# A change to a kernel

A Trainium2 kernel in raw Bass. Each change is traced through the code before it is run; then its result is given, and at the end why.

## The inputs

From the reference program:

~~~python
D_MODEL = 1024
BATCH = 1
SEQ = 512
DEPTH = 2
N_META = 16
GRID_W = 64
Q_BLOCK = 128
HEAD_DIM = 64
A_HEADS = D_MODEL // 256
A_VDIM = 2 * HEAD_DIM
B_HEADS = D_MODEL // 128
B_KV_HEADS = 2
C_HEADS = D_MODEL // 64
C_KV_HEADS = 2
WINDOW = 128
D_FF = 4 * D_MODEL
REL_BUCKETS = 32
REL_MAX_DIST = 128
REL_HEADS = A_HEADS + C_HEADS
ROPE_THETA = 10000.0
ROPE_AXIS_DIM = HEAD_DIM // 2
EPS = 1e-6
NEG_INF = -1e30
N_EVEN = (DEPTH + 1) // 2
N_ODD = DEPTH // 2
A_Q = A_HEADS * 2 * HEAD_DIM
A_K = A_HEADS * 2 * HEAD_DIM
A_V = A_HEADS * A_VDIM
B_Q = B_HEADS * HEAD_DIM
B_K = B_KV_HEADS * HEAD_DIM
B_V = B_KV_HEADS * HEAD_DIM
EVEN_SPLITS = (A_Q, A_Q + A_K, A_Q + A_K + A_V, A_Q + A_K + A_V + B_Q, A_Q + A_K + A_V + B_Q + B_K)
EVEN_IN = A_Q + A_K + A_V + B_Q + B_K + B_V
EVEN_MIX = A_HEADS * A_VDIM + B_HEADS * HEAD_DIM
C_Q = C_HEADS * HEAD_DIM
C_K = C_KV_HEADS * HEAD_DIM
ODD_SPLITS = (C_Q, C_Q + C_K)
ODD_IN = C_Q + 2 * C_K
ODD_MIX = C_HEADS * HEAD_DIM
def setup_inputs(seed=0):
    out = dict(first_inputs(seed))
    for name, value in second_inputs(seed + 1).items():
        if name != "x":
            out[name + "_2"] = value
    return out
def setup_inputs(seed=0):
    import zlib
    import numpy as np
    out = dict(_drawn_inputs(seed))
    spreads = {}
    factors = {'qk_norm': 8.0,
     'sinks': 8.0,
     'g_mix_2': 3.339,
     'a_re_2': 200.0,
     'a_im_2': 77.696,
     'log_dt_2': 95.704,
     'b_re_2': 148.32,
     'b_im_2': 155.528,
     'c_re_2': 154.752,
     'c_im_2': 137.104,
     'g_ffn_2': 3.1}
    for name, (base, spread) in spreads.items():
        noise = np.random.default_rng([zlib.crc32(name.encode()), seed]).standard_normal(out[name].shape)
        drawn = base * np.exp(spread * noise) if base else spread * noise
        out[name] = __import__('jax').numpy.asarray(drawn.astype(out[name].dtype))
    for name, factor in factors.items():
        out[name] = (out[name] * factor).astype(out[name].dtype)
    return out
~~~

## The kernel

This version passes the check below. Parts that the changes do not touch are left out, as marked.

~~~python
from contextlib import ExitStack, contextmanager
import math
import numpy as np
import concourse.bass as bass
from concourse import mybir
F32 = mybir.dt.float32
F32R = mybir.dt.float32r
I32 = mybir.dt.int32
ALU = mybir.AluOpType
ACT = mybir.ActivationFunctionType
AX_X = mybir.AxisListType.X
ds = bass.ds
P = 128
D_MODEL = 1024
SEQ = 512
N_META = 16
LEN = SEQ + N_META
# ... lines 18 to 28 left out
P1, P2, P5, P6, P3, P4, P7 = range(7)
ON_POOL = (P3, P4)
# ... lines 31 to 50 left out
SUPER = 8
# ... lines 52 to 89 left out
class Tally:
    def __init__(self, eng, sems, split=False):
        self.split = split
        self.eng, self.sems, self.n, self.i, self.per = eng, sems, {}, None, {}
    def at(self, name, back=0):
# ... lines 95 to 111 left out
    def loop(self, turns, per):
        before = dict(self.n)
# ... lines 114 to 120 left out
        for name in set(before) | set(self.n):
            grown = self.n.get(name, 0) - before.get(name, 0)
# ... lines 123 to 132 left out
class Projection:
# ... lines 134 to 143 left out
    def run(self, T, emit):
        for n in range(self.peel):
            emit(n * self.body, self.body)
        at = self.peel * self.body
# ... lines 148 to 153 left out
        elif self.turns == 1:
# ... lines 155 to 158 left out
class Quad:
    def __init__(self, g, before, loaded):
        self.g, self.before = g, before
        self.part, self.n = divmod(2 * g, DT)
        self.first, self.last = g % (DT // 2) == 0, g % (DT // 2) == DT // 2 - 1
        if before:
            old = before.block
            self.block = {"B22": old["B11"], "B12": old["T1"], "B11": old["T2"], "B21": old["B22"],
                          "T2": old["T3"], "T3": old["T4"]}
        else:
            self.block = {"B22": 0, "B12": 1, "B11": 2, "B21": 3, "T2": 4, "T3": 5}
        self.block["T1"], self.block["T4"] = self.block["B12"], self.block["B21"]
        for role in ("B22", "B12", "B11", "B21"):
            loaded[self.block[role]] += 16
        self.loaded = {role: loaded[self.block[role]] for role in ("B22", "B12", "B11", "B21")}
        self.sum = {role: 4 * g + n for n, role in enumerate(("T3", "T1", "T2", "T4"), 1)}
        own = [i for i in range(7) if i not in ON_POOL]
# ... lines 176 to 181 stand in the diff
    out, loaded = [], [0] * 6
    for g in range(N_PARTS * DT // 2):
        out.append(Quad(g, out[-1] if out else None, loaded))
    return out
class Begun:
    def __init__(self):
        self.b = self.part = None
        self.done = []
def transposed_blocks_program(nc, a, out):
# ... lines 191 to 233 left out
    for m in range(DT):
        MID += [("gate_ssm", m, 0), ("glu_a", m, 0), ("glu_b", m, 0)]
        mid_step += [[(w_in_2, GATE_COL + D_MODEL + m * P, 0, 8, "hn2")],
                     [(w_glu_a, m * P, 0, 4, "y2", w_glu_b)], []]
# ... lines 238 to 242 left out
    SPREAD_AT, at = {}, 0
    for n in (5, 6, 7):
        for kind, count in (("gate_ssm", 2), ("glu_a", 1), ("glu_b", 1)):
# ... lines 246 to 266 left out
    ctx = ExitStack()
    with ctx:
        def sb(stack, name, shape, dt=F32):
            return stack.enter_context(nc.sbuf_tensor(name, shape, dt))[tuple(slice(None) for _ in shape)]
        h = sb(ctx, "h", [P, DT, LEN])
        raw = sb(ctx, "raw", [P, 4, 8, P])
        w_hi = sb(ctx, "w_hi", [P, 2, 8, P], F32R)
        w_lo = sb(ctx, "w_lo", [P, 2, 8, P], F32R)
        ident = sb(ctx, "ident", [P, P])
        ones = sb(ctx, "ones", [P, P])
        blockones = sb(ctx, "blockones", [P, P])
        gains = sb(ctx, "gains", [P, 80])
        small = sb(ctx, "small", [P, 8])
        sumsq = sb(ctx, "sumsq", [P, LEN])
        rstd = sb(ctx, "rstd", [P, LEN])
        with ExitStack() as s:
            third_lo = sb(s, "third_lo", [P, PART_PAIRS, P], F32R)
        sq = sb(ctx, "sq", [P, 2, LEN])
        stat = sb(ctx, "stat", [P, RING, 8])
        sink8 = sb(ctx, "sink8", [P, 16])
        freq = sb(ctx, "freq", [32, 2])
        d_chunk = sb(ctx, "d_chunk", [P, 32])
        a_pow = sb(ctx, "a_pow", [P, 2, 16, SUPER])
        sb(ctx, "align", [P, 64])
# ... lines 291 to 301 left out
        sb(ctx, "hn_space", [P, 2 * DT * LEN])
# ... lines 303 to 424 left out
            ffn_lo = sb(s, "ffn_lo", [P, FFN_TILES, SEQ], F32R)
            hid_2 = sb(s, "hid_2", [P, 2, 3, SEQ])
            p_in = sb(s, "p_in", [P, 4, 256])
            p_hi = sb(s, "p_hi", [P, 2, SEQ], F32R)
            p_lo = sb(s, "p_lo", [P, 2, SEQ], F32R)
        with ExitStack() as s:
            out_t = sb(s, "out_t", [P, DT, SEQ])
            out_sb = sb(s, "out_sb", [P, 4, D_MODEL])
        acc = [ctx.enter_context(nc.psum_tensor(f"acc{b}", [P, 2, 512], F32))[:, :, :] for b in range(2)]
        both = ctx.enter_context(nc.psum_tensor("tps", [P, 2, 512], F32))[:, :, :]
        tps = [both[:, b, :] for b in range(2)]
        ops_ = [ctx.enter_context(nc.psum_tensor(f"ops{b}", [P, 512], F32))[:, :] for b in range(2)]
        bias_d = nc.dram_tensor("bias_d", [20, N_REL], F32).ap()
        band_d = nc.dram_tensor("band_d", [20, 512], F32).ap()
        bias_a_d = nc.dram_tensor("bias_a_d", [4, P, BIAS_W], F32).ap()
        bands_d = nc.dram_tensor("bands_d", [16, P, 5 * P], F32).ap()
        lead_d = nc.dram_tensor("lead_d", [P, 2 * 16 * N_META], F32).ap()
        ends_d = nc.dram_tensor("ends_d", [2, P, 16 * P], F32).ap()
        ca_d = nc.dram_tensor("ca_d", [2, P, 16 * P], F32).ap()
        kern_d = nc.dram_tensor("kern_d", [2 * P, 512], F32).ap()
        u_d = nc.dram_tensor("u_d", [512, SEQ], F32).ap()
        sems = {n: ctx.enter_context(nc.semaphore(n)) for n in (
# ... lines 447 to 451 left out
            "t_full0", "t_full1", "t_stored0", "t_stored1",
            "o_full0", "o_full1", "o_stored0", "o_stored1",
# ... lines 454 to 457 left out
            "weight_sum", "product_hi", "product_lo", "product_lo_pool", "product", "product_kept",
# ... lines 459 to 468 left out
            "values", "result", "result_last", "gate_full", "last_square", "rstd_tok", "out_act", "out_part", "out_dve", "done")}
        block = ctx.enter_context(nc.Block())
        rstd_tok = stat[:, 0, 0:4]
        no_sums = stat[:, 1, 0:2]
        LATE = (DT - 1) * P
# ... lines 474 to 481 left out
        flat_t = both.rearrange("p f n -> p (f n)")
# ... lines 483 to 486 left out
        SRC = {"hn": (hn_hi, hn_lo, LEN), "mix": None, "mid": (mid_hi, mid_lo, LEN), "hn2": (hr_hi, hr_lo, SEQ), "hq": (hn_hi, hn_lo, SEQ), "mr": (mr_hi, mr_lo, SEQ),
               "attn2": (att_hi, att_lo, SEQ), "y2": (y_hi, y_lo, SEQ), "mixed": (mixed_hi, mixed_lo, SEQ),
# ... lines 489 to 621 left out
        C_PAIRS, WINDOWS, at = [], [], 0
# ... lines 623 to 651 left out
        def bc(t, n):
            return bass.AP(t.tensor, t.offset, [list(x) for x in t.ap] + [[0, n]])
# ... lines 654 to 662 left out
        def result(T, kind=""):
# ... lines 664 to 666 left out
        def others(T, kind=""):
# ... lines 668 to 672 left out
        def _(sp):
# ... lines 674 to 731 left out
            def spread_bands(n):
                hs, at, w = 4 * (n // 2), (0, 3 * P)[n % 2], (3 * P, 2 * P)[n % 2]
                load(bands_d[hs:hs + 4, :, at:at + w],
                     bass.AP(band_d.tensor, band_d.offset + (4 + hs) * 512 + (P - 1, 2 * P - 1)[n % 2],
# ... lines 736 to 747 left out
            def spread_lead(x):
                q0 = (N_META + P, N_META)[x]
                load(lead_d.rearrange("q (x h m) -> x h q m", x=2, h=16)[x],
                     bass.AP(bias_d.tensor, bias_d.offset + 4 * N_REL + REL - q0, [[N_REL, 16], [-1, P], [1, N_META]]),
# ... lines 752 to 776 left out
            def load_blocks(q):
                old = q.before
                for role in ("B22", "B12", "B11", "B21"):
                    if old and role == "B22":
                        sp.wait_ge(sems["product_lo"], old.low[P1])
                        sp.wait_ge(sems["weight_sum"], old.sum["T1"])
                    elif old and role == "B12":
                        sp.wait_ge(sems["product_lo"], old.low[P5])
                        sp.wait_ge(sems["weight_sum"], old.sum["T2"])
                    elif old and role == "B11":
                        sp.wait_ge(sems["product_lo"], old.low[P6])
                        sp.wait_ge(sems["weight_sum"], old.sum["T4"])
                    elif old:
                        sp.wait_ge(sems["product_lo_pool"], old.low[P3])
# ... lines 791 to 834 left out
        def _(pool):
# ... lines 836 to 889 left out
            def product_low(q, i):
                hi, lo = weights_of(q, i)
                pool.wait_ge(sems["product_hi"], q.done(i))
# ... lines 893 to 904 left out
        def _(pe):
# ... lines 906 to 931 left out
            def unit_in_parts(width, pieces):
                x_hi, x_lo = hn_hi, hn_lo
                spans = [(0, 0, 0, SEQ)] if width == SEQ else [(0, LEAD, 0, HALF), (1, 512, HALF, HALF)]
                banks, got = [], []
# ... lines 936 to 949 left out
            def unit_ahead(src, parts, wait_for):
# ... lines 951 to 953 left out
                def part_of(n):
# ... lines 955 to 959 left out
                    for x, k in parts[n]:
# ... lines 961 to 963 left out
                        begun.done.append((x, k))
# ... lines 965 to 1000 left out
            def unit(b, kt, k0, src, first, last, ready=None, again=False, ahead=None, begun=None):
# ... lines 1002 to 1005 left out
                elif begun:
# ... lines 1007 to 1017 left out
                for k in range(kt):
# ... lines 1019 to 1022 left out
                    for x, (at, c, n) in enumerate(spans):
                        out = flat[b][:, at:at + n]
                        s0, s1 = first and k == 0 and not begun, last and k == kt - 1
                        if begun and (x, k) in begun.done:
# ... lines 1027 to 1032 left out
            def project(pj, source=None, ready=None, after_first=None, after={}, after_tile=None, ahead=(), begun=None):
                if ready:
                    T.saw(*ready)
                at_first, ahead = [ready, after_first, begun], list(ahead)
                def emit(m0, n):
                    for m in range(n):
                        for t, tl in enumerate(pj.step):
                            b = at_first[2].b if at_first[2] else open_()
                            k = 0
                            if not tl:
                                _, _, _, kt, src, _ = before[0]
                                close(unit(b, kt, 0, SRC[src], True, True, again=True), b)
                            before = tl
# ... lines 1046 to 1069 left out
            def stats(second, n=DT):
                T.saw("sumsq", n + 1)
                pe.wait_ge(sems["sumsq"], T.at("sumsq"))
                for _, x, n in [(0, real(sumsq), SEQ)] if second else spans1(sumsq):
                    b = open_("o_")
                    close(mm(ops_[b][:, 0:n], ones[:], x, start=True, stop=True), b, "o_")
            def transposes(kind, pairs):
                b = open_(kind)
                for out, x, k in pairs:
                    t = (tps if kind == "t_" else ops_)[b]
                    ins = nc.tensor.transpose(out(t), x, ident[k:k + x.shape[0], k:k + x.shape[0]])
                close(ins, b, kind)
            def attend(pairs, metaT, fill, drain):
# ... lines 1083 to 1110 left out
                def turn_halves(columns):
                    for n, x in enumerate(columns):
                        for r in range(2):
                            rows = slice(64 * r, 64 * r + 64)
                            ins = nc.tensor.transpose(tps[r][0:x.shape[1], 64 * n:64 * n + 64], x[rows, :],
                                                      ident[rows, rows])
                    return ins
                def turn(s):
                    p = pairs[s]
                    if s == 0:
                        for kind in ("t_stored0", "t_stored1"):
# ... lines 1122 to 1142 left out
                    _, which, to = p.turned_metas(ops_[p.b])
                    if p.joint:
                        both_heads = probs_1[0:p.nq, (s + LAG) % RING].rearrange("p o n -> p (o n)")
                        ins = nc.tensor.transpose(to[:, 0, :], both_heads[:, SEQ:SEQ + 2 * N_META], unit)
                    else:
                        for o in heads:
                            ins = nc.tensor.transpose(to[:, o - which.start, :],
                                                      probs_1[0:p.nq, (s + LAG) % RING, o, p.meta:p.meta + N_META], unit)
                    for a, to in p.carried(ops_[p.b]):
                        ins = nc.tensor.transpose(to, a.dest, ident[:])
                    ins.then_inc(sems["p_full"], T.up("p_full"))
                def values(s):
# ... lines 1155 to 1161 left out
                    if p.differ:
                        for k in range(last + 1):
                            for rows, v in p.v:
                                ins = mm(ops_[b][rows, 0:v[k].shape[1]], weights(1, k)[:, rows], v[k],
                                         start=k == 0, stop=k == last)
                    else:
                        for sums in (p.sums_of[n:n + 2] for n in range(0, len(p.sums_of), 2)):
                            for k in range(last + 1):
                                for o, rows, queries, to in sums:
                                    ins = mm(ops_[b][rows, to], p.v[o][k], weights(o, k)[:, queries],
# ... lines 1172 to 1199 left out
            def turn_block(q):
                T.saw(f"x_in{q}", 16)
                pe.wait_ge(sems[f"x_in{q}"], T.at(f"x_in{q}"))
                for k, b in enumerate(first_tiles):
                    ins = nc.tensor.transpose(tps[b][:, q * P:(q + 1) * P], xin[:, q, k * P:(k + 1) * P], ident[:])
# ... lines 1205 to 1230 left out
            def token_stats(k):
# ... lines 1232 to 1236 left out
                for t in range(4):
                    ins = mm(ops_[b][:, t * P:(t + 1) * P], ones[:], diag[:, t, :], start=True, stop=True)
                close(ins, b, "o_")
                b = open_("o_")
                close(mm(ops_[b][:, 0:N_META], ones[0:N_META, :], diag_m[:], start=True, stop=True), b, "o_")
            warm(3)
            turn_x(2)
            def bias_products():
# ... lines 1245 to 1247 left out
                for r in range(0, P, 32):
                    ins = mm(tps[b][r:r + 20, 0:REL_PART], table[r:r + 32, :], onehot[r:r + 32, :],
# ... lines 1250 to 1260 left out
            def kernel_products():
# ... lines 1262 to 1264 left out
                for r in range(4):
                    for ri, pw in enumerate((pw_re, pw_im)):
                        for x in range(4):
                            j = 4 * r + x
                            ins = mm(ops_[b][32 * x:32 * x + 32, r * P:(r + 1) * P], ct_bd[ri][:, j, :],
# ... lines 1270 to 1288 left out
            def head_sums(n):
                def sums():
                    T.saw("head_square")
                    pe.wait_ge(sems["head_square"], T.at("head_square"))
                    for _, x, w in spans1(sq[:, n % 2, :]):
                        b = open_("o_")
                        close(mm(ops_[b][:, 0:w], blockones[:], x, start=True, stop=True), b, "o_")
# ... lines 1296 to 1311 left out
            for kind in ("o_stored0", "o_stored1"):
# ... lines 1313 to 1323 left out
            def down_by_products(part):
                def ready(i, k):
                    form = PRODUCTS[i][1]
                    if form > 2:
                        pe.wait_ge(sems["sums_lo"], part * PART_PAIRS + k + 1)
                    else:
                        pe.wait_ge(sems["hidden_lo"], T.at("hidden_lo", PART_TILES - 1 - 2 * k - (form > 0)))
# ... lines 1331 to 1354 stand in the diff
                    for k in ks:
                        if q.first and i in (P1, P2, P5):
                            ready(i, k)
                        mm(region(q, i), hi[:, k, :], form_hi[:, form, k, :], start=opens and k == 0, stop=False,
                           skip_group_check=not opens)
                        mm(region(q, i), hi[:, k, :], form_lo[:, form, k, :], start=False, stop=False,
                           skip_group_check=not opens)
                def low(q, i, ks):
                    lo, form = weights_of(q, i)[1], PRODUCTS[i][1]
                    opens = i in (P1, P2, P5, P4)
                    pe.wait_ge(sems["product_lo_pool" if i in ON_POOL else "product_lo"], q.low[i])
                    for k in ks:
                        ins = mm(region(q, i), lo[:, k, :], form_hi[:, form, k, :], start=False,
                                 stop=k == PART_PAIRS - 1, skip_group_check=not opens)
                        if k == PART_PAIRS - 1:
                            ins.then_inc(sems["product"], 1)
                def whole(q, i):
# ... lines 1372 to 1378 stand in the diff
                for q in QUADS:
                    if q.part != part:
                        continue
                    whole(q, P1)
                    if q.first:
                        for i in (P2, P5):
# ... lines 1385 to 1387 left out
                        for i in (P2, P5):
                            high(q, i, rest)
                            low(q, i, rest)
                    else:
                        whole(q, P2)
                        whole(q, P5)
                    for i in (P6, P3, P4, P7):
# ... lines 1395 to 1401 left out
            for kind in ("o_stored0", "o_stored1"):
# ... lines 1403 to 1409 left out
            def chunk_ends():
# ... lines 1411 to 1414 left out
                for ri, kind in ((0, "t_"), (1, "o_")):
                    for f in range(2):
                        b = open_(kind)
                        bank = (tps, ops_)[ri][b]
# ... lines 1419 to 1424 left out
            def ssm_outputs(half):
# ... lines 1426 to 1430 left out
                banks = open_("o_"), open_("o_")
                def out(odd, f, w):
                    return ops_[banks[odd]][64 * f:64 * f + 64, w * P:(w + 1) * P]
                def from_chunks(w, quads, first):
                    for odd, f, g in quads:
                        ins = mm(out(odd, f, w).rearrange("p (j c) -> p j c", c=16), u_chunk[:, g, :],
                                 toe_in[:, :, g, :], start=first, stop=not first)
                        if (w, f) == (3, 1):
                            close(ins, banks[odd], "o_")
# ... lines 1440 to 1484 left out
            def group_values(n):
                for kind in ("t_stored0", "t_stored1"):
                    pe.wait_ge(sems[kind], T.at(kind))
                o = open_("o_")
                for b, prev in enumerate(group_keys(n)):
                    out = ops_[o][:, b * P:(b + 1) * P]
# ... lines 1491 to 1499 left out
            def spread_weights(part):
# ... lines 1501 to 1504 left out
                for n in part:
                    b = open_("o_")
                    close(mm(ops_[b][:], sel_r[:, n // 3, :], share[:, n % 3, :], start=True, stop=True), b, "o_")
# ... lines 1508 to 1539 left out
            def both_stats():
# ... lines 1541 to 1545 left out
                close(mm(ops_[b][:], ones[:], sumsq2[:], start=True, stop=True), b, "o_")
                b = open_("o_")
                close(mm(ops_[b][:], ones[:], real(sumsq), start=True, stop=True), b, "o_")
# ... lines 1549 to 1559 left out
            for kind in ("t_stored0", "t_stored1"):
# ... lines 1561 to 1583 left out
            def last_sums(n):
# ... lines 1585 to 1589 left out
                mm(ops_[b][:, 0:2], ones[:], no_sums, start=True, stop=False)
                for x in (sumsq, sq[:, 1, :]):
                    if x is not sumsq:
                        pe.wait_ge(sems["last_square"], T.at("last_square"))
                    for q in range(2):
                        at = (2 * n + q) * P
                        ins = mm(ops_[b][:, q:q + 1], x[:, at:at + P], ones[:, 0:1], start=False,
# ... lines 1597 to 1627 left out
        def _(act):
# ... lines 1629 to 1710 left out
            def stats(second):
                for out in [real(rstd)] if second else [rstd[:, 0:HALF], rstd[:, HALF:LEN]]:
                    b = result(T, "o_")
                    act.wait_ge(sems[f"o_full{b}"], T.at(f"o_full{b}"))
                    fn(out, ops_[b][:, 0:out.shape[1]], ACT.Sqrt, bias=eps, scale=1.0 / D_MODEL).then_inc(
# ... lines 1716 to 1738 left out
            def value_rows():
                for kind in ("t_stored0", "t_stored1"):
# ... lines 1741 to 1747 left out
            def attend(pairs, metaT, last_tile=None):
# ... lines 1749 to 1762 left out
                def copies(s):
# ... lines 1764 to 1767 left out
                    if not p.wide:
                        at = half_places(p)[2 * k]
                        fn(metaT[0:N_META, s % 2].rearrange("p o (r q) -> p r o q", r=2),
                           both[0:N_META, :, at:at + 2 * 64].rearrange("p r (o q) -> p r o q", o=2), ACT.Copy).then_inc(
                            sems["metas"], T.up("metas"))
                        fn(probsT_f[:, s % 2, 0:2 * k, :].rearrange("p n (r q) -> p r n q", r=2),
                           both[:, :, 0:2 * k * 64].rearrange("p r (n q) -> p r n q", q=64), ACT.Copy).then_inc(
                            sems["p_stored"], T.up("p_stored"))
                        return
                    if p.differ:
                        fn(metaT[0:N_META, s % 2, 1].rearrange("p (r q) -> p r q", r=2),
                           both[0:N_META, :, 4 * 64:5 * 64], ACT.Copy).then_inc(sems["metas"], T.up("metas"))
                        fn(probsT_f[:, s % 2, 4:8, :].rearrange("p n (r q) -> p r n q", r=2),
                           both[:, :, 0:4 * 64].rearrange("p r (n q) -> p r n q", q=64), ACT.Copy).then_inc(
# ... lines 1782 to 1787 left out
                    fn(probsT_f[:, s % 2].rearrange("p n (r q) -> p r n q", r=2),
                       both.rearrange("p r (n q) -> p r n q", q=64), ACT.Copy).then_inc(
# ... lines 1790 to 1816 left out
            def tokens_first(vtok, places):
                for c in places:
                    b = result(T, "t_")
                    act.wait_ge(sems[f"t_full{b}"], T.at(f"t_full{b}"))
                    fn(vtok[:, 0:4, c:c + P], tps[b].rearrange("p (s q) -> p s q", q=P), ACT.Copy).then_inc(
# ... lines 1822 to 1824 left out
                    fn(vtok[0:N_META, 4, c:c + P], tps[b][0:N_META, 0:P], ACT.Copy).then_inc(
# ... lines 1826 to 1851 left out
            for k in range(DT):
                if k in (5, 6):
                    b = result(T, "t_")
                    act.wait_ge(sems[f"t_full{b}"], T.at(f"t_full{b}"))
                    fn(real(h[:, k, :]), tps[b], ACT.Copy).then_inc(sems[f"t_stored{b}"], T.up(f"t_stored{b}"))
# ... lines 1857 to 1881 left out
            def token_stats():
                for out in (rstd[:, 0:SEQ], rstd[:, SEQ:LEN]):
                    b = result(T, "o_")
                    act.wait_ge(sems[f"o_full{b}"], T.at(f"o_full{b}"))
                    fn(out, ops_[b][:, 0:out.shape[1]], ACT.Copy).then_inc(sems[f"o_stored{b}"], T.up(f"o_stored{b}"))
# ... lines 1887 to 1978 left out
            def product_high(q, i):
# ... lines 1980 to 1984 left out
                if q.place(i) >= 3:
                    act.wait_ge(sems["product"], q.done(i) - 3)
                elif q.place(i):
                    wait_last()
                elif q.before:
                    act.wait_ge(sems["product"], q.before.done(P7))
# ... lines 1991 to 1994 left out
            def mlp_by_parts():
                for part, pj in enumerate(up_parts):
# ... lines 1997 to 2021 left out
                    act.wait_ge(sems["product"], own[-1].done(P7) - 2)
# ... lines 2023 to 2033 left out
            def tables(m):
                if m == 4:
                    o = result(T, "o_")
                    act.wait_ge(sems[f"o_full{o}"], T.at(f"o_full{o}"))
                    fn(kern[:], ops_[o][:], ACT.Copy).then_inc(
                        sems[f"o_stored{o}"], T.up(f"o_stored{o}"))
                if m >= 5:
                    for n in (2 * (m - 5), 2 * (m - 5) + 1):
# ... lines 2042 to 2045 left out
                        fn(pwt[:, n % 2, :], tps[o][:], ACT.Copy).then_inc(
# ... lines 2047 to 2128 left out
            def copy_values(n):
                b = result(T, "t_")
                act.wait_ge(sems[f"t_full{b}"], T.at(f"t_full{b}"))
                fn(vtok_2[:, n % 2], tps[b].rearrange("p (s q) -> p s q", q=P), ACT.Copy).then_inc(
# ... lines 2133 to 2151 left out
            def keep_outputs(half):
                for odd in range(2):
# ... lines 2154 to 2156 left out
                    fn(y, ops_[b].rearrange("p (w j c) -> p w j c", w=4, j=CHUNK), ACT.Copy).then_inc(
# ... lines 2158 to 2192 left out
            def both_stats():
                for out, e in ((real(rstd), eps_sq), (real(sq[:, 0, :]), eps)):
                    b = result(T, "o_")
                    act.wait_ge(sems[f"o_full{b}"], T.at(f"o_full{b}"))
                    fn(out, ops_[b][:], ACT.Sqrt, bias=e, scale=1.0 / D_MODEL).then_inc(
# ... lines 2198 to 2288 left out
            def round_p():
                for c in range(2):
                    b = result(T, "t_")
                    act.wait_ge(sems[f"t_full{b}"], T.at(f"t_full{b}"))
                    fn(p_hi[:, c, :], tps[b][:], ACT.Copy).then_inc(sems["p_split"], T.up("p_split"))
# ... lines 2294 to 2331 left out
            for n in range(2):
# ... lines 2333 to 2339 left out
                fn(rstd_tok[:, 2 * n:2 * n + 2], ops_[o][:, 0:2], ACT.Sqrt, bias=eps, scale=1.0 / D_MODEL).then_inc(
# ... lines 2341 to 2343 left out
            done = out_sb[:, 2, 0:LATE]
            fn(done, done, ACT.Copy, scale=rstd_tok[:, 2:3]).then_inc(sems["out_act"], T.up("out_act"))
# ... lines 2346 to 2350 left out
            act.wait_ge(sems["done"], T.at("done"))
        @block.vector
        def _(dve):
# ... lines 2354 to 2415 left out
            def odd_keys(m, s, t, b):
                dve.wait_ge(sems[f"full{b}"], T.at(f"full{b}"))
                to = qkv_o[:, DT + 1, :] if m else k_o[:, 0:LEN]
# ... lines 2419 to 2545 left out
            v.tensor_copy(gains[:, 0:16], ops_[b][:, P:P + 16]).then_inc(sems["dve"], T.up("dve"))
            v.tensor_copy(h[:, :, SEQ:LEN], ops_[b][:, 0:P].rearrange("p (k m) -> p k m", m=N_META)).then_inc(
                sems[f"o_stored{b}"], T.up(f"o_stored{b}"))
            def keep_x(k):
                b = result(T, "t_")
                dve.wait_ge(sems[f"t_full{b}"], T.at(f"t_full{b}"))
                v.tensor_copy(real(h[:, k, :]), tps[b][:]).then_inc(sems[f"t_stored{b}"], T.up(f"t_stored{b}"))
# ... lines 2553 to 2573 left out
            v.tensor_copy(gains[:, 16:67], tps[b][:, 16:67]).then_inc(sems[f"t_stored{b}"], T.up(f"t_stored{b}"))
# ... lines 2575 to 2601 left out
            def bias_rows():
                b = result(T, "t_")
                dve.wait_ge(sems[f"t_full{b}"], T.at(f"t_full{b}"))
                for r in range(4):
                    n = min(REL_PART, N_REL - r * REL_PART)
                    ins = v.tensor_scalar(bias_row[:, r * REL_PART:r * REL_PART + n], tps[b][32 * r:32 * r + 20, 0:n],
                                          -1.0, None, ALU.mult)
                ins.then_inc(sems[f"t_stored{b}"], T.up(f"t_stored{b}"))
            def band_rows():
                dve.wait_ge(sems["t_stored0"], T.at("t_stored0"))
                dve.wait_ge(sems["t_stored1"], T.at("t_stored1"))
# ... lines 2613 to 2649 left out
            def product_ops(o_re, o_im, x_re, x_im, y_re, y_im, t0, t1):
                for o, x, y, op in ((t0, x_re, y_re, ALU.mult), (t1, x_im, y_im, ALU.mult), (o_re, t0, t1, ALU.subtract),
                                    (t0, x_im, y_re, ALU.mult), (t1, x_re, y_im, ALU.mult), (o_im, t0, t1, ALU.add)):
# ... lines 2653 to 2655 left out
            def half_product(part, half, o, x, y, sign=1):
                js = slice(8 * half, 8 * half + 8)
                o, xs, ys = o[part][:, js], [z[:, js] for z in x], [z[:, js] for z in y]
                t0, t1 = tmp_s[:, 0], tmp_s[:, 1]
                if part == 0:
                    tt(t0, xs[0], ys[0], ALU.mult)
                    yield
                    tt(t1, xs[1], ys[1], ALU.mult)
                    yield
                    op = ALU.subtract if sign == 1 else ALU.add
                else:
                    tt(t0, xs[1], ys[0], ALU.mult)
                    yield
                    tt(t1, xs[0], ys[1], ALU.mult)
                    yield
                    op = ALU.add if sign == 1 else ALU.subtract
                tt(o, t0, t1, op)
                yield
            def ssm_setup():
# ... lines 2675 to 2682 left out
                v.tensor_copy(par[:, 0:3, :], tps[b][:, 0:96].rearrange("p (a b) -> p a b", b=32)[:, :, 0:16]).then_inc(
                    sems[f"t_stored{b}"], T.up(f"t_stored{b}"))
                dve.wait_ge(sems[f"t_stored{b}"], T.at(f"t_stored{b}"))
                for ri in range(2):
                    b = result(T, "t_")
                    dve.wait_ge(sems[f"t_full{b}"], T.at(f"t_full{b}"))
                    src = tps[b].rearrange("p (t m r c) -> p t m r c", m=4, r=2, c=16)
# ... lines 2690 to 2697 left out
                dve.wait_ge(sems["t_stored0"], T.at("t_stored0"))
                dve.wait_ge(sems["t_stored1"], T.at("t_stored1"))
# ... lines 2700 to 2753 left out
                pw, ops = (pw_re, pw_im), 0
                for part in range(2):
                    for half in range(2):
                        for _ in half_product(part, half, pw, (mid(bb[:, 0]), mid(bb[:, 1])),
                                              (bc(re[:, :, 7::-1], 16), bc(im[:, :, 7::-1], 16))):
                            ops += 1
                            if ops in (3, 6, 9):
# ... lines 2761 to 2765 left out
                step(v.tensor_tensor(skip[96:128].rearrange("p (g c) -> p g c", c=16),
                                     bcm(ident[96:128, 112:128], 32), bc(d_chunk[96:128, :], 16), ALU.mult))
# ... lines 2768 to 2770 left out
                v.tensor_tensor(kern[:], ops_[o][:], skip, ALU.add).then_inc(
# ... lines 2772 to 2778 left out
                ops = 0
                for part in range(2):
                    for half in range(2):
                        for _ in half_product(part, half, pw, (mid(ct[:, 0]), mid(ct[:, 2])),
                                              (bc(re[:, :, 1:9], 16), bc(im[:, :, 1:9], 16)), sign=-1):
                            ops += 1
                            if ops < 12:
# ... lines 2786 to 2798 left out
            def mid(t):
                ap = [list(x) for x in t.ap]
                return bass.AP(t.tensor, t.offset, ap[:2] + [[0, CHUNK]] + ap[2:])
# ... lines 2802 to 2804 left out
            def bcm(t, n):
                ap = [list(x) for x in t.ap]
                return bass.AP(t.tensor, t.offset, ap[:1] + [[0, n]] + ap[1:])
            heads_qk = qkv_e[:, 12:17, :]
            def even_tile(m, s, t, b):
# ... lines 2810 to 2813 left out
                elif x < 8:
# ... lines 2815 to 2873 left out
            def last_keys():
# ... lines 2875 to 2881 left out
                v.tensor_tensor(k[:, 0:N_META], flat_t[:, 512 + c:512 + HALF], rstd[:, SEQ:LEN], ALU.mult).then_inc(
                    sems["dve"], T.up("dve"))
                for b, at, n, c in ((0, LEAD, HALF, 0), (1, 512, HALF - N_META, HALF)):
                    v.tensor_tensor(k[:, N_META + c:N_META + c + n], flat_t[:, at:at + n], rstd[:, c:c + n],
                                    ALU.mult).then_inc(sems[f"t_stored{b}"], T.up(f"t_stored{b}"))
            def last_queries():
# ... lines 2888 to 2891 left out
                v.scalar_tensor_tensor(real(qkv_o[:, DT - 1, :]), tps[b], -SCALE_64, real(rstd), ALU.mult,
# ... lines 2893 to 2921 left out
            def weight_sum(q, role):
                old = q.before
                if role == "T3":
                    dve.wait_ge(sems[f"block{q.block['B22']}"], q.loaded["B22"])
                    dve.wait_ge(sems[f"block{q.block['B12']}"], q.loaded["B12"])
                    if old:
                        dve.wait_ge(sems["product_lo_pool"], old.low[P4])
                    x, y = "B22", "B12"
                elif role == "T1":
                    dve.wait_ge(sems[f"block{q.block['B11']}"], q.loaded["B11"])
                    x, y = "B12", "B11"
                elif role == "T2":
# ... lines 2934 to 2939 left out
                    sems["weight_sum"], 1)
            def product_low(q, i):
                hi, lo = weights_of(q, i)
                dve.wait_ge(sems["product_hi"], q.done(i))
                v.tensor_tensor(lo, block_of(q, PRODUCTS[i][0]), hi.bitcast(F32), ALU.subtract).then_inc(
                    sems["product_lo"], 1)
# ... lines 2946 to 2962 stand in the diff
                v.tensor_tensor(form_lo[:, 3:7, j, :], pair_sums[:], form_hi[:, 3:7, j, :].bitcast(F32),
                                ALU.subtract).then_inc(sems["sums_lo"], 1)
            def mlp_by_parts():
                for part, pj in enumerate(up_parts):
                    own = [q for q in QUADS if q.part == part]
                    def hidden(m, s, t, b):
# ... lines 2969 to 2971 left out
                        if m == PART_TILES - 1:
                            product_low(own[0], P5)
# ... lines 2974 to 2985 left out
                        elif j:
# ... lines 2987 to 2998 left out
                        if m == PART_TILES - 3:
                            weight_sum(own[0], "T2")
                            product_low(own[0], P1)
                        if m == PART_TILES - 2:
                            product_low(own[0], P2)
                    project(pj, hidden)
                    for q in own:
                        if q.first:
# ... lines 3007 to 3013 stand in the diff
                            product_low(q, P2)
                            product_low(q, P5)
# ... lines 3016 to 3029 stand in the diff
                        keep(q, P4)
                        if then:
                            weight_sum(then, "T2")
                        keep(q, P7)
                def hidden_last(m, s, t, b):
                    dve.wait_ge(sems[f"full{b}"], T.at(f"full{b}"))
# ... lines 3036 to 3078 left out
            def repeat(t, *shape):
                ap = [list(x) for x in t.ap]
                return bass.AP(t.tensor, t.offset, ap[:1] + [ap[x] if isinstance(x, int) else [0, x[0]] for x in shape])
            def scan():
                S = state[:, :, :, 1:].rearrange("p r j (c i) -> p r j c i", i=SUPER)
                t0, t1 = (scan_tmp[:, x, 0:2 * 16 * SUPER] for x in range(2))
                def grow(now, before, a_re, a_im, x0, x1):
                    v.tensor_tensor(x0, before, a_re, ALU.mult).then_inc(sems["dve"], T.up("dve"))
                    yield
                    step(v.tensor_tensor(x1, before, a_im, ALU.mult))
# ... lines 3089 to 3095 left out
                x0, x1 = (t.rearrange("p (r j c) -> p r j c", r=2, j=16) for t in (t0, t1))
# ... lines 3097 to 3099 left out
                x0, x1 = (t[:, 0:32].rearrange("p (r j) -> p r j", r=2) for t in (t0, t1))
# ... lines 3101 to 3183 left out
            def group_outputs(n):
# ... lines 3185 to 3187 left out
                v.tensor_copy(reorder(o_2[:, g, hd, :], g), reordered_rows(ops_[o], g)).then_inc(
# ... lines 3189 to 3194 left out
            def keep_ends():
                v.memset(state[:, :, :, 0:1], 0.0).then_inc(sems["dve"], T.up("dve"))
                for ri, kind in ((0, "t_"), (1, "o_")):
                    for f in range(2):
                        b = result(T, kind)
                        dve.wait_ge(sems[f"{kind}full{b}"], T.at(f"{kind}full{b}"))
                        v.tensor_copy(state[:, ri, 8 * f:8 * f + 8, 1:],
                                      (tps, ops_)[ri][b].rearrange("p (j k) -> p j k", j=8)).then_inc(
                            sems[f"{kind}stored{b}"], T.up(f"{kind}stored{b}"))
                for kind in ("t_stored0", "t_stored1", "o_stored0", "o_stored1"):
# ... lines 3205 to 3223 left out
            def rest_of_y(half):
                for part in range(2):
# ... lines 3226 to 3229 left out
                    v.tensor_tensor(by_token(y_lo, half, part), tps[b].rearrange("p (j f k) -> p j f k", j=4, f=2),
# ... lines 3231 to 3234 left out
            def keep_rows(part):
# ... lines 3236 to 3238 left out
                for kind, g in (((0, 0), (0, 1)), ((0, 2), (1, 0)), ((1, 1), (1, 2)))[part]:
# ... lines 3240 to 3243 left out
                    ins = v.tensor_copy(reorder(L[3 * kind + g], g),
                                        reordered_rows(tps[b][32 * place:32 * place + 4, :], g))
                    if (kind, g) in ((1, 0), (1, 2)):
                        ins.then_inc(sems[f"t_stored{b}"], T.up(f"t_stored{b}"))
            def row_tops():
                dve.wait_ge(sems["t_stored0"], T.at("t_stored0"))
                dve.wait_ge(sems["t_stored1"], T.at("t_stored1"))
                tt(L[6], L[0], L[1], ALU.max)
                tt(L[6], L[6], L[2], ALU.max)
            def below_top():
                v.tensor_tensor(lse_t[:, 0:3, :], lse_t[:, 0:3, :], bcm(L[6], 3), ALU.subtract).then_inc(
# ... lines 3255 to 3263 left out
            def group_weights():
                v.memset(share[:].bitcast(F32), 0.0).then_inc(sems["share_cleared"], T.up("share_cleared"))
                v.tensor_tensor(lse_t[:, 0:3, :], lse_t[:, 0:3, :], bcm(L[6], 3), ALU.mult).then_inc(
# ... lines 3267 to 3272 left out
            def combine(part):
                for n in part:
# ... lines 3275 to 3278 left out
                    v.tensor_tensor(o, o, ops_[b][:], ALU.mult).then_inc(sems[f"o_stored{b}"], T.up(f"o_stored{b}"))
# ... lines 3280 to 3292 left out
            def middle_tile(m, s, t, b):
# ... lines 3294 to 3302 left out
                if kind == "qkv":
# ... lines 3304 to 3320 left out
                    if n == 5:
                        if x == 0:
                            assert not list(scanning)
# ... lines 3324 to 3336 left out
                if kind == "gate_ssm":
# ... lines 3338 to 3345 left out
                    if n == 3:
                        row_shares()
                        dve.wait_ge(sems["o_stored0"], T.at("o_stored0"))
# ... lines 3349 to 3413 left out
            for c in range(2):
# ... lines 3415 to 3418 left out
                v.tensor_tensor(p_lo[:, c, :], tps[b][:], p_hi[:, c, :].bitcast(F32), ALU.subtract).then_inc(
# ... lines 3420 to 3430 left out
            def keep_result(k):
                b = result(T, "t_")
                dve.wait_ge(sems[f"t_full{b}"], T.at(f"t_full{b}"))
                v.tensor_copy(out_sb[:, :, k * P:(k + 1) * P], tps[b].rearrange("p (q c) -> p q c", q=4)).then_inc(
# ... lines 3435 to 3455 left out
            for n in range(2):
# ... lines 3457 to 3465 left out
                if n == 0:
                    keep_result(DT - 2)
                    kept = (T.ring["t_"] - 1) % 2
# ... lines 3469 to 3474 left out
                if n == 0:
                    dve.wait_ge(sems[f"t_stored{kept}"], T.at(f"t_stored{kept}"))
                for q in range(2):
# ... lines 3478 to 3480 left out
                    if at != 2:
                        done = out_sb[:, at, 0:LATE]
                        v.tensor_scalar(done, done, rstd_tok[:, at:at + 1], None, ALU.mult).then_inc(
# ... lines 3484 to 3497 left out
~~~

## The check

Each version is built for the chip and then run in the instruction-level simulator with its race detector on. The run must end, and the outputs must be finite and agree with the reference within bounds. A version can fail by a data race, a semaphore race, a deadlock, NaN or inf, wrong values, a read of memory that it has not written, or a refusal by the build. The simulator fills memory that was never written with NaN and refuses most reads of bytes that still belong to an earlier tile.

## Change 1, to the kernel above

~~~diff
--- before.py
+++ after.py
@@ -176,6 +176,8 @@
         self.low = {i: len(x) * g + n for x in (own, ON_POOL) for n, i in enumerate(x, 1)}
     def done(self, i):
         return 7 * self.g + i + 1
+    def kept(self, i):
+        return 5 * self.g + (1, 2, 2, 3, 4, 4, 5)[i]
     def place(self, i):
         return (7 * self.g + i) % (7 * DT // 2)
 def quads():
@@ -1331,24 +1333,23 @@
                 def region(q, i):
                     if i in (P1, P6, P7):
                         return acc[q.g % 2][:, 1, 0:SEQ // 2]
-                    return (ops_[0] if i in (P5, P3) else tps[0] if i == P2 else tps[1])[:, 0:SEQ // 2]
+                    at = 512 if i in (P5, P3) else 256 if i == P2 else 0
+                    return flat_t[:, at:at + SEQ // 2]
                 def open_product(q, i):
                     old = q.before
                     pe.wait_ge(sems["product_hi"], q.done(i))
                     if i == P1 and old and old.before:
-                        pe.wait_ge(sems["product_kept"], old.before.done(P7))
+                        pe.wait_ge(sems["product_kept"], old.before.kept(P7))
                     if i == P2 and old:
-                        pe.wait_ge(sems["product_kept"], old.done(P2))
+                        pe.wait_ge(sems["product_kept"], old.kept(P5))
                     if i == P5 and old:
-                        pe.wait_ge(sems["product_kept"], old.done(P3))
+                        pe.wait_ge(sems["product_kept"], old.kept(P4))
                     if i == P6:
-                        pe.wait_ge(sems["product_kept"], q.done(P1))
+                        pe.wait_ge(sems["product_kept"], q.kept(P1))
                     if i == P3:
-                        pe.wait_ge(sems["product_kept"], q.done(P5))
-                    if i == P4 and old:
-                        pe.wait_ge(sems["product_kept"], old.done(P4))
+                        pe.wait_ge(sems["product_kept"], q.kept(P5))
                     if i == P7:
-                        pe.wait_ge(sems["product_kept"], q.done(P6))
+                        pe.wait_ge(sems["product_kept"], q.kept(P6))
                 def high(q, i, ks):
                     hi, form = weights_of(q, i)[0], PRODUCTS[i][1]
                     opens = i in (P1, P2, P5, P4)
@@ -1372,7 +1373,7 @@
                     open_product(q, i)
                     high(q, i, range(PART_PAIRS))
                     low(q, i, range(PART_PAIRS))
-                for kind in ("t_stored0", "t_stored1", "o_stored0"):
+                for kind in ("t_stored0", "t_stored1"):
                     pe.wait_ge(sems[kind], T.at(kind))
                 T.saw("hidden_lo", PART_TILES)
                 most, rest = range(PART_PAIRS - 1), range(PART_PAIRS - 1, PART_PAIRS)
@@ -2946,17 +2947,21 @@
             def keep(q, i):
                 t1, t2 = token_half(0), token_half(1)
                 x = acc[q.g % 2][:, 1, 0:SEQ // 2]
-                y2, y4, y5 = (t[:, 0:SEQ // 2] for t in (tps[0], tps[1], ops_[0]))
-                to, y = {P1: (h[:, q.n, t1], x), P2: (h[:, q.n, t1], y2), P5: (h[:, q.n + 1, t2], y5),
-                         P6: (h[:, q.n + 1, t1], x), P3: (h[:, q.n + 1, t1], y5), P4: (h[:, q.n, t2], y4),
-                         P7: (h[:, q.n:q.n + 2, t2], bcm(x, 2))}[i]
+                row = list(h.ap[0])
+                at = h.offset + q.n * LEN
+                diagonal = bass.AP(h.tensor, at, [row, [LEN + SEQ // 2, 2], [1, SEQ // 2]])
+                crossed = bass.AP(h.tensor, at + SEQ // 2, [row, [LEN - SEQ // 2, 2], [1, SEQ // 2]])
+                y2_y5 = flat_t[:, 256:768].rearrange("p (f n) -> p f n", f=2)
+                y4_y5 = both[:, :, 0:SEQ // 2]
+                to, y = {P1: (h[:, q.n, t1], x), P5: (diagonal, y2_y5), P6: (h[:, q.n + 1, t1], x),
+                         P4: (crossed, y4_y5), P7: (h[:, q.n:q.n + 2, t2], bcm(x, 2))}[i]
                 dve.wait_ge(sems["product"], q.done(i))
-                if i == P2:
-                    dve.wait_ge(sems["product_kept"], q.done(P1))
-                elif i == P3:
-                    dve.wait_ge(sems["product_kept"], q.done(P6))
+                if i == P5:
+                    dve.wait_ge(sems["product_kept"], q.kept(P1))
+                elif i == P4:
+                    dve.wait_ge(sems["product_kept"], q.kept(P6))
                 elif i == P7:
-                    dve.wait_ge(sems["product_kept"], q.done(P4))
+                    dve.wait_ge(sems["product_kept"], q.kept(P4))
                 v.tensor_tensor(to, to, y, ALU.add).then_inc(sems["product_kept"], 1)
             def sums_low(part, j):
                 dve.wait_ge(sems["sums_hi"], part * PART_PAIRS + j + 1)
@@ -3007,7 +3012,6 @@
                             keep(q, P1)
                             sums_low(part, PART_PAIRS - 1)
                             product_low(q, P6)
-                            keep(q, P2)
                             keep(q, P5)
                             weight_sum(q, "T4")
                         else:
@@ -3016,14 +3020,12 @@
                             keep(q, P1)
                             weight_sum(q, "T4")
                             product_low(q, P6)
-                            keep(q, P2)
                             keep(q, P5)
                         then = None if q.last else QUADS[q.g + 1]
                         keep(q, P6)
                         if then:
                             weight_sum(then, "T3")
                         product_low(q, P7)
-                        keep(q, P3)
                         if then:
                             weight_sum(then, "T1")
                             product_low(then, P1)
~~~

### Trace

1. Hunks in order.
 - `kept(i)` is added, returning `5 * self.g + (1, 2, 2, 3, 4, 4, 5)[i]`, a new count for `product_kept`.
 - `region` moves P5/P3 from `ops_[0]` to `flat_t` columns 512..767, P2 to 256..511 and P4 to 0..255.
 - `open_product` re-bases all its `product_kept` waits. P2 now waits on `old.kept(P5)` and P5 on `old.kept(P4)`, and P4 loses its wait.
 - The entry loop drops `o_stored0`.
 - `keep` merges P2 with P5 and P3 with P4, using hand-built views of `h` and two-block PSUM views.
 - The calls `keep(q, P2)` and `keep(q, P3)` go, in both branches and in the common part.

2. Does the count match the increments? `P1, P2, P5, P6, P3, P4, P7 = range(7)`, so the table reads P1 1, P2 2, P5 2, P6 3, P3 4, P4 4, P7 5. The vector engine now issues keep P1, P5, P6, P4, P7, each with one `then_inc(sems["product_kept"], 1)`. Quad 0 ends at 5, quad 1 runs 6 to 10, and quad 3 runs 16 to 20. These match `5 * g`. Any other user of `product_kept` would lie in the left-out lines. None is printed, so nothing is concluded about one.

3. Do the merged destinations name the same elements?
 - `h` is `[P, DT, LEN]`, with real tokens at 0..511 (`h[:, :, SEQ:LEN]` takes the metas). With LEN = 528, `diagonal` steps 528 + 256 = 784 from `q.n * 528`. Block 0 is tile n, tokens 0..255, and block 1 is tile n+1, tokens 256..511.
 - Those were the targets of P2 and P5, taking `token_half` (its body is left out) as the two halves in order.
 - `crossed` starts at +256 and steps 272. Block 0 is tile n, tokens 256..511, and block 1 is at n*528 + 528, so tile n+1, tokens 0..255. Those were the targets of P4 and P3.
 - For n = 6 the last element is 6*528 + 784 + 255 = 4207, below 8*528 = 4224. No access leaves the row.

4. Do the sources pair up?
 - `flat_t[:, 256:768]` split in two gives 256..511 (P2) and 512..767 (P5).
 - `both[:, :, 0:256]` gives bank 0 columns 0..255 (P4) and bank 1 columns 0..255, that is flat 512..767 (P3 added on P5).
 - Each addition has one PSUM tensor input and one SBUF tensor input with fp32 output to SBUF. The Trainium skill's PSUM page allows one PSUM tensor input on the vector engine. Dim 0 remains the row step from `h.ap[0]`, and the later steps stay in the row. The operands are legal.

5. Accumulation bits. `start` on P2 and on P4 clears the bits of all of bank 0.
 - P2 has finished by the time P4 opens, since PE issues its matmuls in order and they complete in order. Only bits are cleared, so no sum is lost.
 - P3 does not start. It needs the bits of flat 512..767, set by P5, and between P5 and P3 nothing starts a group in bank 1: P6 is in `acc` and P4 comes later, in bank 0.
 - On a first quad P2 and P5 interleave, but in different banks. Lines 1385 to 1387 are left out. The sums are right.

6. Is reading P2 late safe? `keep(q, P5)` waits for `q.done(P5)`, which implies P2 is done. P4 of the same quad writes bank 0 while that keep may read it. P4 has no wait of its own, but P3 stands before it on PE with `q.kept(P5)`. For quad 0 that is 2, raised by exactly that keep. Closed.

7. The removed P4 wait. P4 of quad 1 rewrites columns 0..255 read by `keep(0, P4)`. P5 of quad 1 waits for `old.kept(P4)` = 4 and precedes P4 on PE. It also covers P5's own bank 1 write against that keep. Closed by `if i == P5 and old`.

8. P2 of the next quad. It writes bank 0 columns 256..511 and waits for `old.kept(P5)` = 2 when g = 1. Its own columns are free, since `keep(0, P5)` was the last reader. But `keep(0, P4)` also reads bank 0, columns 0..255, and raises the count only from 3 to 4. Is anything else holding P2 back?
 - `product_hi >= q.done(P2)` = 9. ACT's `product_high(q, P2)` has place 8, so it waits for `product >= 6`, which is `old.done(P4)`: the product is finished, but not its keep.
 - PE before it: P7 of quad 0 needs `kept(P6)` = 3. P1 of quad 1 has no kept wait, as `old.before` is None, and for g = 2 it waits for kept 5, the keep of quad 0.
 - `low(1, P1)` needs `product_low(then, P1)`. The vector engine issues that immediately before `keep(q, P4)`, so it orders nothing about the keep.
 - `low(1, P2)` needs a `product_low` issued after the keep, but `high(1, P2)` writes first, with `start=opens and k == 0`.
 - The loads gate roles by `product_lo`, `weight_sum` and `product_lo_pool`. The printed waits there never name a keep of P4, and `weight_sum(then, "T2")`, issued after the keep, is not waited for by `open_product` for P2. Lines 1980 to 1984 of `product_high` are left out and are not guessed at.

9. So for quad 1 the state `product_kept` = 3 lets PE write bank 0 in `high(1, P2)` while the vector engine reads bank 0 in `keep(0, P4)`. The vector engine has a two-block addition of 512 elements to run just after the increment that frees the last part of P1, so the two can be close in time. The skill's PSUM page makes any TensorE write beside a vector read in one bank and quadrant a collision even at disjoint columns, and asks for guarding by bank. Quads 2 and 3 repeat it: for g = 2 the wait is 7, while the keep of P4 gives 9. Before the change P2 was alone in `tps[0]` and P4 in `tps[1]`, so the old wait sufficed.

10. Remaining places.
 - P1/P6/P7 stay in `acc[g % 2]`. P6 waits for `kept(P1)`, P7 for `kept(P6)`, and P1 for the quad two back. These correspond to the old waits.
 - Dropping `o_stored0` is consistent, since `ops_[0]` is no longer written here. The entry waits on both `t_stored` still cover the two banks used.
 - On `h`, keep P5 waits for `kept(P1)` (same tile n, first half), keep P4 for `kept(P6)` (same tile n+1, first half), and P7 for `kept(P4)`, which also follows P5's second half.
 - No cycle appears: each kept wait on PE names a keep whose product was issued earlier.

11. Weighing. Addressing, sums, counts and liveness hold on the printed lines. The fault found is the missing order between `keep(old, P4)` and the opening matmul of P2 in the same PSUM bank, first met at quad 1. The bytes are disjoint, so finite values would probably be right and only a bank-level or bounding-range race test reports it. The forecast is a data race in the form of a PSUM bank conflict, with some doubt about the left-out ACT waits and how finely the detector looks.

Verdict before the run: it fails with a data race (chance of passing: 30 in 100).

### Result

The version failed with a data race.

~~~text
PsumBankConflict: PSUM bank conflict (core 0): PE WRITE(tps) and the earlier DVE READ(tps) both use PSUM bank 4, partitions 0-31, and nothing orders them: the earlier instruction is DVE instruction #1069 and engine PE is only synchronized with DVE instructions through #1068.
Prior Instruction I-18953 : DVE TensorTensor wait:S[product_kept]>=3 out=[dt.float32@h_set+256:[[4224, 128], [272, 2], [1, 256]]] in=[dt.float32@h_set+256:[[4224, 128], [272, 2], [1, 256]], dt.float32@tps_set:[[1024, 128], [512, 2], [1, 256]]] op=AluOpType.add  update:S[product_kept]++1
Current Instruction I-8812 :  PE Matmult wait:S[product_kept]>=2 out=[dt.float32@tps_set+256:[[1024, 128], [1, 256]]] in=[dt.float32r@form_hi_set+1536:[[10752, 128], [1, 256]], dt.float32r@w_hi_set+1024:[[2048, 128], [1, 128]]] start_tensor_calc=True stop_tensor_calc=False tile_size=(128, 128) tile_position=(0, 0) 
~~~

## Trying a fix

Steps 8 and 9 found this fault. The DVE read with `product_kept`>=3 is `keep(0, P4)`; the PE write at `tps_set+256` with >=2 is P2 of quad 1, sharing bank 4. P2 must wait for count 4, `old.kept(P4)`, before opening the bank.

~~~diff
--- before.py
+++ after.py
@@ -1342,5 +1342,5 @@
                         pe.wait_ge(sems["product_kept"], old.before.kept(P7))
                     if i == P2 and old:
-                        pe.wait_ge(sems["product_kept"], old.kept(P5))
+                        pe.wait_ge(sems["product_kept"], old.kept(P4))
                     if i == P5 and old:
                         pe.wait_ge(sems["product_kept"], old.kept(P4))
~~~

P2 now waits for 4 at quad 1 and 9 at quad 2, so both readers of bank 0 are finished. The printed work before `keep(q, P4)` needs no product of the next P2, so no cycle appears. P4 stays behind P3 and its wait for `q.kept(P5)`. The remaining risk is a left-out user of `product_kept` or of the two banks after the last quad. Chance of passing: 85 in 100.

The patched version passed the check.

The run confirms that `old.kept(P4)` closes the reported pair; the patched version was not run on a chip. It is a cure: P2 now really starts after the last read of its bank. It gives up the overlap of P2 with the previous quad's keep of P4, and leaves the same wait on P5 redundant. Waiting for `q.kept(P4)` before P7 would also order the pair, but puts the wait two products earlier, ahead of P7 and of the next quad's P1; that form was not run.

## Why change 1 failed

The rule that decides the case is on the Trainium skill's PSUM page: a TensorE write and a VectorE read must be ordered per bank and 32-partition quadrant, not per address; both accesses here span all 128 partitions, so sharing the bank is enough. Before the change P2 was alone in `tps[0]` and P4 in `tps[1]`, so a wait for the last reader of P2's own columns was enough.

A chip would be harmed if the two overlap. The PSUM page measured `PSUM_COLLISION` (status 1004) and wrong data for TensorE writes against VectorE reads, disjoint columns included.

The trace in hindsight. The forecast of the trace was right, and by the true cause. Step 8 decided it by finding the opening matmul of P2 held at too low a count, and step 9 named the shared bank. Both hold. Recounted: kept values 2, 3, 4 for quad 0 and 7, 9 for quad 1; offsets 784 and 272; the ACT wait of 9 − 3 = 6.

The results settle two doubts: disjoint columns do not exempt a pair in one bank from the checker, and nothing in the left-out lines, 1980 to 1984 included, orders this pair. Step 11's remark that values would probably be right was a guess and stays not run. Step 3 took the body of `token_half` from its name. The pass of the patched version shows no second fault that the check sees behind the first.

To carry over. When PSUM regions are repacked so that two products share a bank and reads are merged, recheck each opening matmul against the last reader of any column of that bank on the same 32-partition quadrants, not only of its own columns.
